# A change to a kernel

A Trainium2 kernel in Tile for eight cores. Each change is traced through the code before it is run; then its result is given, and at the end why.

## The inputs

From the reference program:

~~~python
D_MODEL = 2048
BATCH = 1
SEQ = 512
DEPTH = 1
HEAD_DIM = 128
MIX_W = D_MODEL
RET_HEADS = (MIX_W // 2) // HEAD_DIM
RET_W = RET_HEADS * HEAD_DIM
RET_CHUNK = 128
DSA_HEADS = (MIX_W // 2) // HEAD_DIM
DSA_KV_HEADS = 2
DSA_W = DSA_HEADS * HEAD_DIM
DSA_KV_W = DSA_KV_HEADS * HEAD_DIM
IDX_HEADS = 16
IDX_DIM = 64
TOPK_MAX = 256
Q_BLOCK = 128
D_FF = 4 * D_MODEL
N_MOD = 6
IN_SPLITS = (RET_W, RET_W, RET_W, RET_W,
             DSA_W, DSA_KV_W, DSA_KV_W,
             IDX_HEADS * IDX_DIM, IDX_DIM, IDX_HEADS)
IN_WIDTH = sum(IN_SPLITS)
EPS = 1e-6
kernel_name = "hybrid_retention_dsa_adaln_block"
_drawn_inputs = setup_float32
def setup_float32(seed: int = 0) -> dict:
    key = jax.random.key(0)
    ks = jax.random.split(key, 16)
    nrm = jax.random.normal
    f32 = jnp.float32
    return {
        "x": nrm(ks[0], (BATCH, SEQ, D_MODEL), f32),
        "c": nrm(ks[1], (BATCH, D_MODEL), f32),
        "w_ada": nrm(ks[2], (DEPTH, D_MODEL, N_MOD * D_MODEL), f32) * (0.5 * D_MODEL ** -0.5),
        "b_ada": nrm(ks[3], (DEPTH, N_MOD * D_MODEL), f32) * 0.01,
        "norm1_g": 1.0 + 0.02 * nrm(ks[4], (DEPTH, D_MODEL), f32),
        "norm2_g": 1.0 + 0.02 * nrm(ks[5], (DEPTH, D_MODEL), f32),
        "w_in": nrm(ks[6], (DEPTH, D_MODEL, IN_WIDTH), f32) * (D_MODEL ** -0.5),
        "ret_beta": 1.0 + 0.02 * nrm(ks[7], (DEPTH, RET_W), f32),
        "q_norm_g": 1.0 + 0.02 * nrm(ks[8], (DEPTH, HEAD_DIM), f32),
        "k_norm_g": 1.0 + 0.02 * nrm(ks[9], (DEPTH, HEAD_DIM), f32),
        "idx_k_norm_g": 1.0 + 0.02 * nrm(ks[10], (DEPTH, IDX_DIM), f32),
        "dsa_beta": 1.0 + 0.02 * nrm(ks[11], (DEPTH, DSA_W), f32),
        "w_out": nrm(ks[12], (DEPTH, MIX_W, D_MODEL), f32) * (MIX_W ** -0.5),
        "w_mlp1": nrm(ks[13], (DEPTH, D_MODEL, D_FF), f32) * (D_MODEL ** -0.5),
        "w_mlp2": nrm(ks[14], (DEPTH, D_FF, D_MODEL), f32) * (D_FF ** -0.5),
    }
def setup_float32(seed=0):
    import zlib
    import numpy as np
    out = dict(_drawn_inputs(seed))
    spreads = {}
    factors = {'b_ada': 3.281,
     'norm1_g': 8.0,
     'norm2_g': 21.226,
     'ret_beta': 36.558,
     'q_norm_g': 8.0,
     'k_norm_g': 8.0,
     'idx_k_norm_g': 8.0,
     'dsa_beta': 25.912}
    for name, (base, spread) in spreads.items():
        noise = np.random.default_rng([zlib.crc32(name.encode()), seed]).standard_normal(out[name].shape)
        drawn = base * np.exp(spread * noise) if base else spread * noise
        out[name] = __import__('jax').numpy.asarray(drawn.astype(out[name].dtype))
    for name, factor in factors.items():
        out[name] = (out[name] * factor).astype(out[name].dtype)
    return out
def setup_inputs():
    return {k: jnp.asarray(v).astype(jnp.bfloat16) for k, v in setup_float32(0).items()}
~~~

## The kernel

This version passes the check below. Parts that the changes do not touch are left out, as marked.

~~~python
import numpy as np
import ml_dtypes
from concourse import bass, mybir
BF = mybir.dt.bfloat16
F16 = mybir.dt.float16
F32 = mybir.dt.float32
OP = mybir.AluOpType
AF = mybir.ActivationFunctionType
AX = mybir.AxisListType
ENG = mybir.EngineType
EPS = 1e-6
NEG = -1e30
LOW = -3e38
A8 = ("core_a", "core_b", "hbm")
def input_shard_spec():
    return {
        "w_out": (None, None, A8),
        "w_mlp1": (None, None, A8),
        "w_mlp2": (None, None, A8),
    }
def _tables():
    f4, bf, f2 = np.float32, ml_dtypes.bfloat16, np.float16
# ... lines 23 to 74 left out
def kernel(tc, ins, outs):
# ... lines 76 to 93 left out
    ):
        def T(shape, dt, name, pool_=per):
            return pool_.tile(shape, dt, name=name)
        def acc(name="acc"):
            return psa.tile([128, 512], F32, name=name, tag="acc")
        def scp(name="scp", dt=F32):
            return pss.tile([128, 512], dt, name=name, tag="sc")
        def mps(name="mps", dt=F32):
            return psm.tile([128, 512], dt, name=name, tag="m")
        def view(base, off, shape, dt):
            n = int(np.prod(shape[1:])) * (2 if dt == F32 else 1)
            ap = base[:, off : off + n]
            ap = ap if dt == BF else ap.bitcast(dt)
            if len(shape) == 3:
                ap = ap.rearrange("p (a b) -> p a b", a=shape[1])
            return ap
        arena = T([128, 32768], BF, "arena")
        U = [T([128, 4096], BF, f"U{h}") for h in range(2)]
        wout = T([128, 16, 256], BF, "wout")
# ... lines 113 to 115 left out
        aAG = [[arena[:, o : o + 4096].rearrange("p (r f) -> p r f", r=8) for o in aoff[h]] for h in range(2)]
        slotAG = [arena[:, 16384 + 2048 * h : 18432 + 2048 * h].rearrange("p (r f) -> p r f", r=8) for h in range(2)]
        slot16 = [slotAG[h].bitcast(F16) for h in range(2)]
        yrAG = [arena[:, 24576 + 2048 * h : 26624 + 2048 * h].rearrange("p (r f) -> p r f", r=8) for h in range(2)]
        ydAG = [arena[:, 28672 + 2048 * h : 30720 + 2048 * h].rearrange("p (r f) -> p r f", r=8) for h in range(2)]
# ... lines 121 to 128 left out
        wi1t = [b1.tile([128, 3, 4, 128], BF, name=f"wi1_{q}", offset=3072 * q) for q in range(4)]
        wad = [b1.tile([128, 16, 256], BF, name=f"wad{i}", offset=12288 + 8192 * i) for i in range(2)]
        wi2 = [b2.tile([128, 16, 128], BF, name=f"wi2_{i}", offset=4096 * i) for i in range(4)]
        xg = b2.tile([128, 16, 512], BF, name="xg", offset=16384)
# ... lines 133 to 138 left out
        ) as cc:
            nsem = [0]
            def AG(out, in_, pat="R p f -> S p R f"):
                s = cc.sems[nsem[0]]
                nsem[0] += 1
                inc = cc.remote_dma_broadcast_einops(out, in_, remote_sem=s, repeat=pat)
                cc.wait_inc(s, inc, acquire=[out])
            def A2A(out, in_):
                s = cc.sems[nsem[0]]
                nsem[0] += 1
                inc = cc.remote_dma_broadcast_einops(out, in_, remote_sem=s, rearrange="R p S f -> S p R f")
                cc.wait_inc(s, inc, acquire=[out])
            def after(ins_, dep):
                tc.add_manual_dep(ins_.ins, dep.ins.name, mybir.DependencyInfo(mybir.DependencyClass.Sync, mybir.DependencyReason.DATA))
# ... lines 153 to 163 left out
            D = T([128, 512], F32, "D")
# ... lines 165 to 175 left out
            def load_ada(m, tile):
                return sp(out=tile[:], in_=wada[:, :, bass.ds(pid * 256 + m * 2048, 256)])
            def load_x(q):
                return sp(out=x[q], in_=xin[:, :, 512 * q : 512 * (q + 1)])
            def load_wi1(q):
                ks = slice(4 * q, 4 * q + 4)
                sp(out=wi1t[q][:, 0], in_=win[:, ks, bass.ds(pid * 128 + 5632, 128)])
                sp(out=wi1t[q][:, 1], in_=win[:, ks, bass.ds(soff, 128)])
                sp(out=wi1t[q][:, 2], in_=win[:, ks, bass.ds(pid * 128 + 4096, 128)])
            def load_wi2(i, kh):
                ks = slice(8 * kh, 8 * kh + 8)
                return sp(out=wi2[i][:, ks, :], in_=win[:, ks, bass.ds(pid * 128 + 1024 * i, 128)])
# ... lines 188 to 200 left out
            sgn, ff, f1, A1, A2, f6 = (pc[:, i : i + 1] for i in range(6))
            ones32 = T([128, 128], F32, "ones32")
            pool.memset(ones32[:], 1.0)
            onesb = T([128, 1], BF, "onesb")
            pool.memset(onesb[:], 1.0)
            onesD = T([128, 128], F32, "onesD")
            pool.memset(onesD[:], 1.0 / 128)
            epsc = T([128, 1], F32, "epsc")
            pool.memset(epsc[:], EPS)
# ... lines 210 to 213 left out
            pool.memset(mb[0][:], 0.0)
            id32 = T([128, 128], F32, "id32")
            idE = T([128, 128], F32, "idE")
            idA2 = T([128, 128], F32, "idA2")
            onesA = T([128, 128], F32, "onesA")
            warm = arena[:, 24576:25088]
            dve.memset(warm, 0.0)
            def warmup(n):
                ps = mps("warm")
                for _ in range(n):
                    pe.matmul(ps[:], warm[:, 0:128], warm, start=True, stop=True)
            warmup(13)
            cf = T([128, 16], F32, "cf")
            dve.tensor_scalar(cf[:], cc_raw[:], -80.0, None, op0=OP.max)
            ce = T([128, 16], F32, "ce")
            act.activation(ce[:], cf[:], AF.Exp, scale=-1.0)
            dve.tensor_scalar(ce[:], ce[:], 1.0, None, op0=OP.add)
            cr = T([128, 16], F32, "cr")
            dve.reciprocal(cr[:], ce[:])
# ... lines 233 to 247 left out
            def ada(m, wt_):
                ps = mps("adaps")
                for j in range(2):
                    for k in range(16):
                        pe.matmul(ps[:, 2 * j : 2 * j + 2], wt_[:, k, 128 * j : 128 * (j + 1)], chl[:, k, :], start=k == 0, stop=k == 15)
                sb = rot.tile([128, 4], F32, name="adasb", tag="adasb")
                dve.tensor_copy(sb[:], ps[:, 0:4])
                for j in range(2):
                    r_ = dve.scalar_tensor_tensor(mods[:, m, j : j + 1], sb[:, 2 * j : 2 * j + 1], cols[:, 16 + 6 * j + m : 17 + 6 * j + m], sb[:, 2 * j + 1 : 2 * j + 2], op0=OP.add, op1=OP.add)
                return r_
# ... lines 258 to 294 left out
            def squares(aa):
                for a in aa:
                    junk = view(arena, 20480, [128, 1024], BF).rearrange("p (q d) -> p q d", q=2)
                    act.activation(junk, x2d[:, a], AF.Square, accum_out=ssq[:, a : a + 1])
            def gram(q):
                for k in range(4 * q, 4 * q + 4):
                    for a in range(4):
                        xa = xT[:, k, 128 * a : 128 * (a + 1)]
                        pe.matmul(psG[:, 128 * a : 128 * (a + 1)], xa, xa, start=(k == 8 and a == 0), stop=(k == 15 and a == 3))
            wlo = [view(U[1], 2048 * c, [128, 16, 128], F16) for c in range(2)]
            wd = b1.tile([128, 16, 128], F16, name="wd", offset=28672)
# ... lines 306 to 313 left out
            def mm_sl(q):
                for k in range(4 * q, 4 * q + 4):
                    pe.matmul(p_sl[:], wlo[1][:, k, :], xT[:, k, :], start=k == 0, stop=k == 15)
            def mm_hi(q):
                for k in range(4 * q, 4 * q + 4):
                    pe.matmul(p_iq[:], whp[:, 2 * k, :], xT[:, k, :], start=k == 0, stop=False)
            def mm_lo(q):
                for k in range(4 * q, 4 * q + 4):
                    pe.matmul(p_iq[:], wlo[0][:, k, :], xT[:, k, :], start=False, stop=False)
            def mk_wd(q):
                for k in range(4 * q, 4 * q + 4):
                    dve.tensor_scalar(wd[:, k, :], wi1t[k // 4][:, 2, k % 4, :], gp[:, k : k + 1], None, op0=OP.mult)
            def mm_dq(q):
                for k in range(4 * q, 4 * q + 4):
                    pe.matmul(p_dq[:], wd[:, k, :], xT[:, k, :], start=k == 0, stop=False)
            def make_xg(q):
                for k in range(4 * q, 4 * q + 4):
                    dve.tensor_scalar(xg[:, k, :], xT[:, k, :], gp[:, k : k + 1], None, op0=OP.mult)
# ... lines 332 to 343 left out
            def biases(lo, blocks):
# ... lines 345 to 349 left out
                sb = rot.tile([128, 8], F32, name="biassb", tag="biassb")
# ... lines 351 to 353 left out
            def w1col(c):
                return lambda k: wi1t[k // 4][:, c, k % 4, :]
# ... lines 356 to 406 left out
            def fill(g, n):
                for _ in range(n):
                    if next(g, "end") == "end":
                        return
            slot_in = [view(arena, 256 * h, [128, 256], F16) for h in range(2)]
            a2aI = [view(U[0], 2048 + 768 * h, [128, 8, 48], F32) for h in range(2)]
            a2aQI = view(U[0], 3584, [128, 8, 32], F32)
            def own(ap):
                return ap.rearrange("p (b s j) -> p b s j", b=2, s=8)
            def tmp(name, bufs=2):
                return rot.tile([128, 256], F32, name=name, tag=name, bufs=bufs)
            class H:
                pass
            P = [H(), H()]
            def half(h):
                return slice(256 * h, 256 * (h + 1))
            def slot1a(h):
                o = P[h]
                o.vs = tmp("vs")
                dve.scalar_tensor_tensor(o.vs[:], rms_b[:, half(h)], bias[:, 1:2], p_sl[:, half(h)], op0=OP.mult, op1=OP.add)
                o.sq = tmp("sq")
                act.activation(o.sq[:], o.vs[:], AF.Square)
            def slot1c(h):
                pe.matmul(pss_[h][:, 0:256], idA2[:], rms2[:, half(h)], start=True, stop=False)
            def slot1b(h):
                pe.matmul(pss_[h][:, 0:256], onesA[:], P[h].sq[:], start=False, stop=True)
            def rs_of(ps):
                m2 = tmp("m2")
                act.activation(m2[:], ps[:, 0:256], AF.Ln)
                act.activation(m2[:], m2[:], AF.Exp, scale=-0.5)
                return m2
            def slot2(h):
                o = P[h]
                m2 = rs_of(pss_[h])
                sv = tmp("sv", 1)
                dve.scalar_tensor_tensor(sv[:], o.vs[:], sgn, m2[:], op0=OP.mult, op1=OP.mult)
                hi = rot.tile([128, 256], F16, name="hi", tag="hi", bufs=1)
                dve.tensor_copy(hi[:], sv[:])
                r_ = dve.scalar_tensor_tensor(slot_in[h], hi[:], f6, sv[:], op0=OP.mult, op1=OP.add)
                AG(slotAG[h], slot_in[h].bitcast(BF))
                return r_
            def add_bias(pp, c, i):
                dve.tensor_scalar(dg[:, i, :], id32[:], bias[:, c : c + 1], None, op0=OP.mult)
                pe.matmul(pp[:], dg[:, i, :], rms_b, start=False, stop=True)
            def add_bias16(pp, c, i):
                dve.tensor_scalar(dgb[:, i, :], idb, bias[:, c : c + 1], None, op0=OP.mult)
                pe.matmul(pp[:], dgb[:, i, :], rb16[:], start=False, stop=True)
            def dq1(h):
                o = P[h]
                sq = tmp("sq")
                act.activation(sq[:], p_dq[:, half(h)], AF.Square)
                o.psd = mps("msq_d")
                pe.matmul(o.psd[:, 0:256], idE[:], rms2[:, half(h)], start=True, stop=False)
                pe.matmul(o.psd[:, 0:256], onesD[:], sq[:], start=False, stop=True)
            def slot_copy(h):
                k16 = a2aI[h].bitcast(F16)
                act.copy(k16[:, :, 64:96].rearrange("p s (b j) -> p b s j", b=2), own(slot_in[h]))
            def iq_out(h):
                iv = a2aI[h][:, :, 0:32].rearrange("p s (b j) -> p b s j", b=2)
                r_ = act.copy(iv, own(p_iq[:, half(h)]))
                A2A(a2aO[h][:], a2aI[h])
                return r_
            def q_out(h):
                m2 = rs_of(P[h].psd)
                k16 = a2aQI.bitcast(F16)
                qv = k16[:, :, 32 * h : 32 * h + 32].rearrange("p s (b j) -> p b s j", b=2)
                for b in range(2):
                    ts = slice(256 * h + 128 * b, 256 * h + 128 * (b + 1))
                    r_ = dve.scalar_tensor_tensor(
                        qv[:, b], p_dq[:, ts].rearrange("p (s j) -> p s j", s=8), gqk[:], own(m2[:])[:, b], op0=OP.mult, op1=OP.mult)
                return r_
            slot1c(0)
            slot1c(1)
# ... lines 480 to 498 left out
            mk_wd(3)
            colps = scp("colps2", BF)
            pe.transpose(colps[:, 0:14], rowsC[:], idb[0:14, 0:14])
            colC = T([128, 14], F32, "colC")
# ... lines 503 to 509 left out
            xo = T([128, 2, 512], BF, "xo")
            sp(out=xo[:], in_=xT[:, bass.ds(pid * 2, 2), :])
            bulk = []
            def throttled(d, n=2):
                if len(bulk) >= n:
                    after(d, bulk[-n])
                bulk.append(d)
            def load_ada2(m, t_):
                for kh in range(2):
                    throttled(sp(out=t_[:, 8 * kh : 8 * kh + 8, :], in_=wada[:, 8 * kh : 8 * kh + 8, bass.ds(pid * 256 + m * 2048, 256)]))
            for i in range(1, 4):
                for kh in range(2):
                    d_ = load_wi2(i, kh)
                    if i == 1 and kh == 0:
                        after(d_, last)
                    throttled(d_)
            throttled(sp(out=tcs[:], in_=dcs[:, :]))
            throttled(sp(out=D[:], in_=dpd[bass.ds(pid, 1), :, :].rearrange("o p f -> p (o f)")))
            w1h = [None, None]
            w1in = ins["w_mlp1"][0].rearrange("(k p) c -> p k c", p=128)
            def load_w1(i):
                w1h[i] = b1.tile([128, 16, 512], BF, name=f"w1_{i}", offset=16384 * i)
                for kh in range(4):
                    throttled(sp(out=w1h[i][:, 4 * kh : 4 * kh + 4, :], in_=w1in[:, 4 * kh : 4 * kh + 4, 512 * i : 512 * (i + 1)]))
            def w1(k, f):
                return w1h[f // 4][:, k, 128 * (f % 4) : 128 * (f % 4 + 1)]
# ... lines 536 to 541 left out
            L = [view(arena, 22528 + 256 * h, [128, 128], F32) for h in range(2)]
            Z = [view(arena, 23040 + 256 * h, [128, 128], F32) for h in range(2)]
            pool.memset(orig[1][:, 192:256], LOW)
            def ik1(h):
                o = P[h]
                o.psk = mps("psk")
                for i, r in enumerate((4, 5, 6)):
                    pe.matmul(o.psk[:, 0:256], selik, slot16[h][:, r, :], start=i == 0, stop=i == 2)
                o.sq = tmp("sq")
                act.activation(o.sq[:], o.psk[:, 0:256], AF.Square)
# ... lines 552 to 558 left out
            def ik3(h):
                dve.scalar_tensor_tensor(ik[:, half(h)], P[h].psk[:, 0:256], idxg, P[h].rs[:], op0=OP.mult, op1=OP.mult)
# ... lines 561 to 569 left out
            def qq_copy():
                a16 = a2aQ[:].bitcast(F16)
                for h in range(2):
                    act.copy(qq[h], a16[:, :, 32 * h : 32 * h + 32].rearrange("p r (b j) -> p b r j", b=2))
            def hw2(h):
                dve.tensor_tensor(S32[h][:, :, 0:16], P[h].psw[:, 0:64].rearrange("p (a j) -> p a j", a=4), mask16.unsqueeze(1).to_broadcast([128, 4, 16]), op=OP.mult)
            def scores(b, name):
                h, bb, nk = b // 2, b % 2, 128 * (b + 1)
                r_ = []
                for e in range(2):
                    pr = slice(64 * e, 64 * e + 64)
                    psc = scp("psc")
                    pe.matmul(psc[:, 0:nk], iqq[h][pr, bb].rearrange("p r j -> p (r j)"), ik[pr, 0:nk], start=True, stop=True)
                    r = tmp("vs") if b == 1 else b2.tile([128, 512], F32, name=f"r{name}{e}", offset=4096 * (b % 2) + 2048 * e)
                    act.activation(r[:, 0:nk], psc[:, 0:nk], AF.Relu)
                    r_.append(r)
                return r_
            def wsum(b, r_, pscore, g0):
                h, bb = b // 2, b % 2
                w = 64 * (b + 1)
                for hf in range(2):
                    po = pscore[32 * (g0 + hf) : 32 * (g0 + hf) + 32, 0:w]
                    for e in range(2):
                        pe.matmul(po, S32[h][:, 2 * e + bb, :], r_[e][:, w * hf : w * (hf + 1)], start=e == 0, stop=(e == 1 and hf == 0))
                    if hf == 1:
                        pe.matmul(po[:, w - 128 : w], sel16, cbt[:], start=False, stop=True)
            def gen_sort(h):
                G, W = ((64, 128), (128, 256))[h]
# ... lines 598 to 612 left out
            def vtrans(h):
                for g in range(2):
                    ps = mps("vtp", F16)
                    for c in range(2):
                        pe.transpose(ps[:, 128 * c : 128 * (c + 1)], slot16[h][:, 2 + g, 128 * c : 128 * (c + 1)], id16)
                    act.copy(vg[g][:, 2 * h : 2 * h + 2, :], ps[:, 0:256].rearrange("p (c d) -> p c d", c=2))
            def gen_dsa(b):
                h, bb, nk = b // 2, b % 2, 128 * (b + 1)
                psl = scp("psl")
                for g in range(2):
                    q = qq[h][:, bb, 4 * g : 4 * g + 4, :].rearrange("p r j -> p (r j)")
                    for hh in range(h + 1):
                        lo, hi = 256 * hh, min(nk, 256 * (hh + 1))
                        pe.matmul(psl[64 * g : 64 * g + 64, lo:hi], q, slot16[hh][:, g, 0 : hi - lo], start=hh == 0, stop=False)
                if b == 0:
                    pe.matmul(psl[:, 0:128], rep[0], cbt[:], start=False, stop=True)
                else:
                    w = nk // 2
                    g0 = 2 if b == 3 else 0
                    for hf in range(2):
                        pe.matmul(psl[:, w * hf : w * (hf + 1)], rep[g0 + hf], mb[h][:, 0:w], start=False, stop=hf == 1)
                nmx = rot.tile([128, 1], F32, name="nmx", tag="nmx")
                dve.tensor_reduce(nmx[:], psl[:, 0:nk], axis=AX.X, op=OP.max, negate=True)
                p = view(arena, 23552 + 512 * (b % 2), [128, 512], F16)
                sm = rot.tile([128, 1], F32, name="sm", tag="sm")
                act.activation(p[:, 0:nk], psl[:, 0:nk], AF.Exp, bias=nmx[:], accum_out=sm[:])
                yield
                rs = rot.tile([128, 1], F32, name="rs", tag="rs")
                dve.reciprocal(rs[:], sm[:])
                dve.tensor_scalar(p[:, 0:nk], p[:, 0:nk], rs[:], None, op0=OP.mult)
                pst = mps("pst", F16)
                for c in range(b + 1):
                    pe.transpose(pst[:, 128 * c : 128 * (c + 1)], p[:, 128 * c : 128 * (c + 1)], id16)
                pT = rot.tile([128, 512], F16, name="pT", tag="pT")
                act.copy(pT[:, 0:nk], pst[:, 0:nk])
                yield
                pso = mps("pso")
                for g in range(2):
                    for c in range(b + 1):
                        pe.matmul(pso[:, 64 * g : 64 * g + 64], vg[g][:, c, :], pT[:, 128 * c + 64 * g : 128 * c + 64 * g + 64], start=c == 0, stop=c == b)
                dve.tensor_tensor(ydin[h][:, :, bb, :], pso[:, 0:128].rearrange("p (h j) -> p h j", h=8), dsab.unsqueeze(2).to_broadcast([128, 8, 16]), op=OP.mult)
                yield
            rot_qk = [view(arena, 3072 + 512 * i, [128, 512], BF) for i in range(2)]
            rv16 = [view(arena, 1024 + 512 * i, [128, 512], BF) for i in range(2)]
            def rotate1(i):
                pp = p_qk[i]
                add_bias16(pp, 3 + i, 1 + i)
                act.copy(rv16[i], pp[:])
            swb = [view(arena, 6656 + 512 * i, [128, 512], BF) for i in range(2)]
            def rotate2(i):
                ps = mps("swp")
                pe.matmul(ps[:], swapm, rv16[i], start=True, stop=True)
                act.copy(swb[i], ps[:])
            def rotate3(i):
                dve.tensor_tensor(rv16[i], rv16[i], cos, op=OP.mult)
                dve.tensor_tensor(swb[i], swb[i], sin, op=OP.mult)
                dve.tensor_tensor(rot_qk[i], rv16[i], swb[i], op=OP.add)
# ... lines 670 to 673 left out
            def bias_vg():
                for i in range(2):
                    dve.tensor_scalar(dgb[:, 3 + i, :], idb, bias[:, 5 + i : 6 + i], None, op0=OP.mult)
            pvg = [None] * 4
            def gen_vg():
                for a in range(4):
                    pvg[a] = acc(f"pvg{a}")
                    for k in range(16):
                        for i in range(2):
                            pe.matmul(pvg[a][:, 128 * i : 128 * (i + 1)], xg[:, k, 128 * a : 128 * (a + 1)], wi2[2 + i][:, k, :], start=(k == 0 and i == 0), stop=False)
                        if k % 2 == 1:
                            yield
                    pe.matmul(pvg[a][:, 0:256], rb16[:, 128 * a : 128 * (a + 1)], dgb[:, 3:5, :].rearrange("p a d -> p (a d)"), start=False, stop=True)
            def vg_out(a):
                act.activation(rv[:, a, :], pvg[a][:, 0:128], AF.Copy, scale=rstdc[:, a : a + 1])
                act.activation(sg[:, a, :], pvg[a][:, 128:256], AF.Copy, scale=rstdc[:, a : a + 1])
            def gate(h):
                lo = 256 * h
                sgf = sg.rearrange("p a d -> p (a d)")[:, lo : lo + 256]
                e_ = sge[:, lo : lo + 256]
                dve.tensor_scalar(e_, sgf, -80.0, None, op0=OP.max)
                act.activation(e_, e_, AF.Exp, scale=-1.0)
                act.activation(e_, e_, AF.Ln, bias=1.0)
                act.activation(e_, e_, AF.Exp, scale=-1.0)
                dve.tensor_tensor(sgf, sgf, e_, op=OP.mult)
            sS = [view(arena, 6656 + (0, 512, 896, 1152)[i], [128, 512 - 128 * i], BF) for i in range(4)]
            def ret_scores(i):
                N = 512 - 128 * i
                ps = scp("psS")
                pe.matmul(ps[:, 0:N], rot_qk[1][:, 128 * i : 128 * (i + 1)], rot_qk[0][:, 128 * i : 512], start=True, stop=True)
                dve.scalar_tensor_tensor(sS[i], ps[:, 0:N], rstdc[:, i : i + 1], D[:, 0:N], op0=OP.mult, op1=OP.mult)
            yrin = [T([128, 256], BF, f"yrin{h}") for h in range(2)]
            def gen_ret(j):
                pso = mps("pso_r")
                for i in range(j + 1):
                    pe.matmul(pso[:, 0:128], sS[i][:, 128 * (j - i) : 128 * (j - i + 1)], rv[:, i, :], start=i == 0, stop=i == j)
                st = rot.tile([128, 6], F32, name="st", tag="st")
                mv = rot.tile([128, 2], F32, name="mv", tag="mv")
                dve.bn_stats(st[:], pso[:, 0:128])
                dve.bn_aggr(mv[:], st[:])
                lr = rot.tile([128, 1], F32, name="lr", tag="lr")
                act.activation(lr[:], mv[:, 1:2], AF.Ln, bias=mse[:, j : j + 1])
                act.activation(lr[:], lr[:], AF.Exp, scale=-0.5)
                sgr = rot.tile([128, 128], F32, name="sgr", tag="sgr")
                act.activation(sgr[:], sg[:, j, :], AF.Copy, scale=lr[:])
                yield
                y = rot.tile([128, 128], BF, name="y", tag="y")
                dve.scalar_tensor_tensor(y[:], pso[:, 0:128], mv[:, 0:1], sgr[:], op0=OP.subtract, op1=OP.mult)
                pst = scp("pst_r", BF)
                pe.transpose(pst[:, 0:128], y[:], idb)
                act.activation(yrin[j // 2][:, 128 * (j % 2) : 128 * (j % 2 + 1)], pst[:, 0:128], AF.Copy, scale=retb)
                if j % 2 == 1:
                    AG(yrAG[j // 2], yrin[j // 2][:])
                yield
            mse = T([128, 4], F32, "mse")
            ik1(0)
            mm_dq(0)
            ik2(0)
# ... lines 732 to 735 left out
            ik1(1)
            psA = acc("pscoreA")
            r1 = scores(1, "a")
            mm_dq(2)
            ik2(1)
            wsum(1, r1, psA, 0)
            act.copy(orig[0][0:64, 0:128], psA[0:64, 0:128])
            g_sA = gen_sort(0)
            hw1(1)
# ... lines 745 to 747 left out
            wsc2 = b1.tile([128, 16, 256], BF, name="wsc2", offset=16384)
            wsh2 = b1.tile([128, 16, 256], BF, name="wsh2", offset=24576)
# ... lines 750 to 777 left out
            rotate1(1)
            d0, d1 = gen_dsa(0), gen_dsa(1)
            fill(d0, 1)
            fill(d1, 1)
            biases(5, [lambda k, i=i: wi2[i][:, k, :] for i in (2, 3)])
            rotate2(0)
            rotate2(1)
            ada(2, wad2)
            wg2 = arena[:, 8192:12288].rearrange("p (k c) -> p k c", k=16)
            load_ada2(5, wg2)
            load_w1(0)
            bias_vg()
            g_vg = gen_vg()
            fill(g_vg, 3)
            fill(d0, 1)
            fill(d1, 1)
            vtrans(1)
            fill(g_vg, 6)
            rotate3(0)
            rotate3(1)
            vg_out(0)
            fill(d0, 1)
            fill(d1, 1)
            AG(ydAG[0], ydin[0][:].rearrange("p h b j -> p (h b j)"))
            fill(g_vg, 9)
            vg_out(1)
            ret_scores(0)
            ret_scores(1)
            gate(0)
            rr = [gen_ret(j) for j in range(4)]
            r2 = scores(2, "b")
            ada(4, wsc2)
            fill(rr[0], 1)
            fill(rr[1], 1)
            psB = acc("pscoreB")
            wsum(2, r2, psB, 0)
            act.copy(orig[1][0:64, 0:192], psB[0:64, 0:192])
            fill(rr[0], 1)
            fill(rr[1], 1)
            ada(3, wsh2)
            AG(sh2AG[:], mods[:, 3, :])
            load_w1(1)
            ada(5, wg2)
            gate1 = mods[:, 2, :]
            g2s = T([128, 2], F32, "g2s")
            dve.scalar_tensor_tensor(g2s[:], mods[:, 4, :], 1.0, colC[:, 12:14], op0=OP.add, op1=OP.mult)
            g_sB = gen_sort(1)
            w2c = [None] * 4
            def load_w2():
                for i in range(4):
                    w2c[i] = b2.tile([128, 16, 256], BF, name=f"w2_{i}", offset=8192 * i)
                    for kh in range(2):
                        throttled(sp(out=w2c[i][:, 8 * kh : 8 * kh + 8, :], in_=w2in[:, 16 * i + 8 * kh : 16 * i + 8 * kh + 8, :]))
            def w2(k):
                return w2c[k // 16][:, k % 16, :]
            x1 = T([128, 2, 512], BF, "x1")
            rstd2 = [T([128, 2], F32, f"rstd2{h}") for h in range(2)]
            rms2b = [T([128, 256], F32, f"rms2b{h}") for h in range(2)]
            pm = [None, None]
            def wout_part(h, first, last_, rhs, k0):
                if first:
                    pm[h] = acc("pm")
                for j in range(2):
                    for k in range(8):
                        pe.matmul(pm[h][:, 256 * j : 256 * (j + 1)], wout[:, k0 + k, 128 * j : 128 * (j + 1)], rhs[:, k], start=(first and j == 0 and k == 0), stop=(last_ and j == 1 and k == 7))
            def wout_a(h):
                wout_part(h, h == 1, h == 0, yrAG[h], 0)
            def wout_b(h):
                wout_part(h, h == 0, h == 1, ydAG[h].rearrange("p c (h b j) -> p h b c j", h=8, b=2), 8)
            def resid(h):
                hs = half(h)
                u = rot.tile([128, 2, 256], BF, name="u", tag="vs")
                sq = rot.tile([128, 2, 256], BF, name="sqx", tag="sq")
                for j in range(2):
                    dve.scalar_tensor_tensor(x1[:, j, hs], pm[h][:, 256 * j : 256 * (j + 1)], gate1[:, j : j + 1], xo[:, j, hs], op0=OP.mult, op1=OP.add)
                    act.activation(sq[:, j, :], x1[:, j, hs], AF.Square)
                    dve.tensor_scalar(u[:, j, :], x1[:, j, hs], g2s[:, j : j + 1], None, op0=OP.mult)
                AG(uAG[h], u[:].rearrange("p j t -> p (j t)"))
                ps = mps("ssqp")
                for t in range(2):
                    for j in range(2):
                        pe.matmul(ps[:, t : t + 1], sq[:, j, 128 * t : 128 * (t + 1)], onesb[:], start=j == 0, stop=j == 1)
                si = T([128, 2], F32, f"ssqi{h}")
                dve.tensor_copy(si[:], ps[:, 0:2])
                AG(ssqAG[h][:], si[:])
            def norm_x1(h):
                m = T([128, 2], F32, f"m{h}")
                dve.tensor_reduce(m[:], ssqAG[h][:].rearrange("p r t -> p t r"), axis=AX.X, op=OP.add)
                dve.tensor_scalar(m[:], m[:], 1.0 / 2048, EPS, op0=OP.mult, op1=OP.add)
                dve.reciprocal(rstd2[h][:], m[:])
                ln = T([128, 2], F32, f"ln{h}")
                act.activation(ln[:], m[:], AF.Ln)
                act.activation(ln[:], ln[:], AF.Exp, scale=0.5)
                ps = mps("rms2p")
                for t in range(2):
                    dve.tensor_scalar(dg[:, 2 * h + t, :], id32[:], ln[:, t : t + 1], None, op0=OP.mult)
                    pe.matmul(ps[:, 128 * t : 128 * (t + 1)], ones32[:], dg[:, 2 * h + t, :], start=True, stop=True)
                act.copy(rms2b[h][:], ps[:, 0:256])
            x1t = T([128, 4, 256], BF, "x1t")
            def x1_tok(h):
                for t in range(2 * h, 2 * h + 2):
                    ps = scp("x1tp", BF)
                    for j in range(2):
                        pe.transpose(ps[:, 128 * j : 128 * (j + 1)], x1[:, j, 128 * t : 128 * (t + 1)], idb)
                    act.copy(x1t[:, t, :], ps[:, 0:256])
            b2c = T([128, 8], F32, "b2c")
            def mlp1(h, f, ain):
                pz = acc("pz")
                for k in range(16):
                    pe.matmul(pz[:, 0:256], w1(k, f), uAG[h][:, k // 2, 256 * (k % 2) : 256 * (k % 2 + 1)], start=k == 0, stop=k == 15)
                zz = rot.tile([128, 256], F32, name="zz", tag="m2")
                dve.scalar_tensor_tensor(zz[:], rms2b[h][:], b2c[:, f : f + 1], pz[:, 0:256], op0=OP.mult, op1=OP.add)
                dve.scalar_tensor_tensor(ain[:, f % 2, :], zz[:], 0.0, zz[:], op0=OP.max, op1=OP.mult)
            def mlp1_half(h, hook=None):
                for c in range(4):
                    ain = rot.tile([128, 2, 256], BF, name="ain", tag="ain", bufs=3)
                    for i in range(2):
                        mlp1(h, 2 * c + i, ain)
                        if hook:
                            hook(2 * c + i)
                    AG(aAG[h][c], ain[:].rearrange("p i t -> p (i t)"))
            g2b = T([128, 256], F32, "g2b")
            def gen_mlp2(h, t):
                py = acc("py")
                for c in range(4):
                    for r in range(8):
                        for i in range(2):
                            pe.matmul(py[:, 0:256], aAG[h][c][:, r, 256 * i + 128 * t : 256 * i + 128 * (t + 1)], w2(8 * r + 2 * c + i), start=(c, r, i) == (0, 0, 0), stop=(c, r, i) == (3, 7, 1))
                        if r % 4 == 3:
                            yield
                o1 = rot.tile([128, 256], F32, name="o1", tag="m2")
                dve.scalar_tensor_tensor(o1[:], py[:, 0:256], rstd2[h][:, t : t + 1], g2b[:], op0=OP.mult, op1=OP.mult)
                ob = rot.tile([128, 256], BF, name="ob", tag="ob")
                dve.tensor_tensor(ob[:], o1[:], x1t[:, 2 * h + t, :], op=OP.add)
                AG(outAG[h][t], ob[:])
                r0 = 256 * h + 128 * t
                nc.sync.dma_start(out=outs[0][0, r0 : r0 + 128, :].rearrange("p (r f) -> p r f", r=8), in_=outAG[h][t])
            wout_b(0)
            r3 = scores(3, "c")
            wsum(3, r3, psB, 2)
            act.copy(orig[1][64:128, :], psB[64:128, 0:256])
            wout_a(0)
            resid(0)
            sh2 = T([128, 16], BF, "sh2")
            dve.tensor_copy(sh2[:], sh2AG[:].rearrange("p r j -> p (r j)"))
            def b2_half(lo):
                ps = mps("psb2")
                for f in range(4):
                    for k in range(16):
                        pe.matmul(ps[:, f : f + 1], w1(k, lo + f), sh2[:, k : k + 1], start=k == 0, stop=k == 15)
                dve.tensor_copy(b2c[:, lo : lo + 4], ps[:, 0:4])
            b2_half(0)
            x1_tok(0)
            psg = mps("psg")
            for i in range(2):
                dve.tensor_scalar(dg[:, i, :], id32[:], mods[:, 5, i : i + 1], None, op0=OP.mult)
                pe.matmul(psg[:, 128 * i : 128 * (i + 1)], ones32[:], dg[:, i, :], start=True, stop=True)
            act.copy(g2b[:], psg[:, 0:256])
            fill(g_sB, 1)
            fill(g_vg, 4)
            fill(g_sB, 1)
            norm_x1(0)
            d2, d3 = gen_dsa(2), gen_dsa(3)
            def hook(f):
                if f == 0:
                    b2_half(4)
                    fill(g_vg, 5)
                    vg_out(2)
                    fill(g_sB, 2)
                elif f == 1:
                    fill(g_vg, 99)
                    vg_out(3)
                    gate(1)
                    for i in range(2, 4):
                        ret_scores(i)
                    fill(g_sB, 2)
                elif f == 2:
                    load_w2()
                    fill(rr[2], 1)
                    fill(rr[3], 1)
                    fill(g_sB, 2)
                elif f == 3:
                    fill(rr[2], 1)
                    fill(rr[3], 1)
                    fill(g_sB, 2)
                elif f == 4:
                    wout_a(1)
                    fill(g_sB, 2)
                else:
                    fill(g_sB, 3)
            mlp1_half(0, hook)
            g20 = gen_mlp2(0, 0)
            fill(g_sB, 99)
            fill(d2, 1)
            fill(d3, 1)
            fill(g20, 2)
            fill(d2, 1)
            fill(d3, 1)
            fill(g20, 2)
            fill(d2, 1)
            fill(d3, 1)
            AG(ydAG[1], ydin[1][:].rearrange("p h b j -> p (h b j)"))
            fill(g20, 99)
            wout_b(1)
            resid(1)
            g21 = gen_mlp2(0, 1)
            fill(g21, 5)
            x1_tok(1)
            norm_x1(1)
            fill(g21, 99)
            mlp1_half(1)
            for t in range(2):
                fill(gen_mlp2(1, t), 99)
~~~

## The check

Each version is built for the chip and then run in the instruction-level simulator with its race detector on. The run must end, and the outputs must be finite and agree with the reference within bounds. A version can fail by a data race, a semaphore race, a deadlock, NaN or inf, wrong values, a read of memory that it has not written, or a refusal by the build. The simulator fills memory that was never written with NaN and refuses most reads of bytes that still belong to an earlier tile. Tile gives a tile its slot at its first write; tiles of one tag take their slots in the order in which the code first writes them, while other ready work may be reordered; a deadlock over slots is found when the kernel is built.

## Change 1, to the kernel above

~~~diff
--- before.py
+++ after.py
@@ -203,7 +203,7 @@
             pool.memset(ones32[:], 1.0)
             onesb = T([128, 1], BF, "onesb")
             pool.memset(onesb[:], 1.0)
-            onesD = T([128, 128], F32, "onesD")
+            onesD = T([128, 128], BF, "onesD")
             pool.memset(onesD[:], 1.0 / 128)
             epsc = T([128, 1], F32, "epsc")
             pool.memset(epsc[:], EPS)
@@ -215,7 +215,7 @@
             id32 = T([128, 128], F32, "id32")
             idE = T([128, 128], F32, "idE")
             idA2 = T([128, 128], F32, "idA2")
-            onesA = T([128, 128], F32, "onesA")
+            onesA = T([128, 128], BF, "onesA")
             warm = arena[:, 24576:25088]
             dve.memset(warm, 0.0)
             def warmup(n):
@@ -424,12 +424,12 @@
                 o = P[h]
                 o.vs = tmp("vs")
                 dve.scalar_tensor_tensor(o.vs[:], rms_b[:, half(h)], bias[:, 1:2], p_sl[:, half(h)], op0=OP.mult, op1=OP.add)
-                o.sq = tmp("sq")
-                act.activation(o.sq[:], o.vs[:], AF.Square)
+                o.sq = rot.tile([128, 2, 256], BF, name="sqb", tag="sq")[:, 0, :]
+                act.activation(o.sq, o.vs[:], AF.Square)
             def slot1c(h):
                 pe.matmul(pss_[h][:, 0:256], idA2[:], rms2[:, half(h)], start=True, stop=False)
             def slot1b(h):
-                pe.matmul(pss_[h][:, 0:256], onesA[:], P[h].sq[:], start=False, stop=True)
+                pe.matmul(pss_[h][:, 0:256], onesA[:], P[h].sq, start=False, stop=True)
             def rs_of(ps):
                 m2 = tmp("m2")
                 act.activation(m2[:], ps[:, 0:256], AF.Ln)
@@ -453,11 +453,11 @@
                 pe.matmul(pp[:], dgb[:, i, :], rb16[:], start=False, stop=True)
             def dq1(h):
                 o = P[h]
-                sq = tmp("sq")
-                act.activation(sq[:], p_dq[:, half(h)], AF.Square)
+                sq = rot.tile([128, 2, 256], BF, name="sqb", tag="sq")[:, 0, :]
+                act.activation(sq, p_dq[:, half(h)], AF.Square)
                 o.psd = mps("msq_d")
                 pe.matmul(o.psd[:, 0:256], idE[:], rms2[:, half(h)], start=True, stop=False)
-                pe.matmul(o.psd[:, 0:256], onesD[:], sq[:], start=False, stop=True)
+                pe.matmul(o.psd[:, 0:256], onesD[:], sq, start=False, stop=True)
             def slot_copy(h):
                 k16 = a2aI[h].bitcast(F16)
                 act.copy(k16[:, :, 64:96].rearrange("p s (b j) -> p b s j", b=2), own(slot_in[h]))
@@ -510,7 +510,7 @@
             xo = T([128, 2, 512], BF, "xo")
             sp(out=xo[:], in_=xT[:, bass.ds(pid * 2, 2), :])
             bulk = []
-            def throttled(d, n=2):
+            def throttled(d, n=3):
                 if len(bulk) >= n:
                     after(d, bulk[-n])
                 bulk.append(d)
@@ -640,6 +640,7 @@
                 rs = rot.tile([128, 1], F32, name="rs", tag="rs")
                 dve.reciprocal(rs[:], sm[:])
                 dve.tensor_scalar(p[:, 0:nk], p[:, 0:nk], rs[:], None, op0=OP.mult)
+                yield
                 pst = mps("pst", F16)
                 for c in range(b + 1):
                     pe.transpose(pst[:, 128 * c : 128 * (c + 1)], p[:, 128 * c : 128 * (c + 1)], id16)
@@ -687,15 +688,17 @@
             def vg_out(a):
                 act.activation(rv[:, a, :], pvg[a][:, 0:128], AF.Copy, scale=rstdc[:, a : a + 1])
                 act.activation(sg[:, a, :], pvg[a][:, 128:256], AF.Copy, scale=rstdc[:, a : a + 1])
-            def gate(h):
+            def gate(h, st):
                 lo = 256 * h
                 sgf = sg.rearrange("p a d -> p (a d)")[:, lo : lo + 256]
                 e_ = sge[:, lo : lo + 256]
-                dve.tensor_scalar(e_, sgf, -80.0, None, op0=OP.max)
-                act.activation(e_, e_, AF.Exp, scale=-1.0)
-                act.activation(e_, e_, AF.Ln, bias=1.0)
-                act.activation(e_, e_, AF.Exp, scale=-1.0)
-                dve.tensor_tensor(sgf, sgf, e_, op=OP.mult)
+                if st == 0:
+                    dve.tensor_scalar(e_, sgf, -80.0, None, op0=OP.max)
+                    act.activation(e_, e_, AF.Exp, scale=-1.0)
+                    act.activation(e_, e_, AF.Ln, bias=1.0)
+                    act.activation(e_, e_, AF.Exp, scale=-1.0)
+                else:
+                    dve.tensor_tensor(sgf, sgf, e_, op=OP.mult)
             sS = [view(arena, 6656 + (0, 512, 896, 1152)[i], [128, 512 - 128 * i], BF) for i in range(4)]
             def ret_scores(i):
                 N = 512 - 128 * i
@@ -719,12 +722,27 @@
                 yield
                 y = rot.tile([128, 128], BF, name="y", tag="y")
                 dve.scalar_tensor_tensor(y[:], pso[:, 0:128], mv[:, 0:1], sgr[:], op0=OP.subtract, op1=OP.mult)
+                yield
                 pst = scp("pst_r", BF)
                 pe.transpose(pst[:, 0:128], y[:], idb)
                 act.activation(yrin[j // 2][:, 128 * (j % 2) : 128 * (j % 2 + 1)], pst[:, 0:128], AF.Copy, scale=retb)
                 if j % 2 == 1:
                     AG(yrAG[j // 2], yrin[j // 2][:])
                 yield
+            x1 = T([128, 2, 512], BF, "x1")
+            rstd2 = [T([128, 2], F32, f"rstd2{h}") for h in range(2)]
+            rms2b = [T([128, 256], F32, f"rms2b{h}") for h in range(2)]
+            pm = [None, None]
+            def wout_part(h, first, last_, rhs, k0):
+                if first:
+                    pm[h] = acc("pm")
+                for j in range(2):
+                    for k in range(8):
+                        pe.matmul(pm[h][:, 256 * j : 256 * (j + 1)], wout[:, k0 + k, 128 * j : 128 * (j + 1)], rhs[:, k], start=(first and j == 0 and k == 0), stop=(last_ and j == 1 and k == 7))
+            def wout_a(h):
+                wout_part(h, h == 1, h == 0, yrAG[h], 0)
+            def wout_b(h):
+                wout_part(h, h == 0, h == 1, ydAG[h].rearrange("p c (h b j) -> p h b c j", h=8, b=2), 8)
             mse = T([128, 4], F32, "mse")
             ik1(0)
             mm_dq(0)
@@ -789,8 +807,8 @@
             bias_vg()
             g_vg = gen_vg()
             fill(g_vg, 3)
-            fill(d0, 1)
-            fill(d1, 1)
+            fill(d0, 2)
+            fill(d1, 2)
             vtrans(1)
             fill(g_vg, 6)
             rotate3(0)
@@ -801,22 +819,27 @@
             AG(ydAG[0], ydin[0][:].rearrange("p h b j -> p (h b j)"))
             fill(g_vg, 9)
             vg_out(1)
+            gate(0, 0)
             ret_scores(0)
             ret_scores(1)
-            gate(0)
             rr = [gen_ret(j) for j in range(4)]
             r2 = scores(2, "b")
-            ada(4, wsc2)
+            gate(0, 1)
             fill(rr[0], 1)
             fill(rr[1], 1)
+            wout_b(0)
             psB = acc("pscoreB")
             wsum(2, r2, psB, 0)
+            fill(rr[0], 2)
+            fill(rr[1], 2)
             act.copy(orig[1][0:64, 0:192], psB[0:64, 0:192])
-            fill(rr[0], 1)
-            fill(rr[1], 1)
+            r3 = scores(3, "c")
+            ada(4, wsc2)
             ada(3, wsh2)
             AG(sh2AG[:], mods[:, 3, :])
             load_w1(1)
+            wsum(3, r3, psB, 2)
+            act.copy(orig[1][64:128, :], psB[64:128, 0:256])
             ada(5, wg2)
             gate1 = mods[:, 2, :]
             g2s = T([128, 2], F32, "g2s")
@@ -830,20 +853,6 @@
                         throttled(sp(out=w2c[i][:, 8 * kh : 8 * kh + 8, :], in_=w2in[:, 16 * i + 8 * kh : 16 * i + 8 * kh + 8, :]))
             def w2(k):
                 return w2c[k // 16][:, k % 16, :]
-            x1 = T([128, 2, 512], BF, "x1")
-            rstd2 = [T([128, 2], F32, f"rstd2{h}") for h in range(2)]
-            rms2b = [T([128, 256], F32, f"rms2b{h}") for h in range(2)]
-            pm = [None, None]
-            def wout_part(h, first, last_, rhs, k0):
-                if first:
-                    pm[h] = acc("pm")
-                for j in range(2):
-                    for k in range(8):
-                        pe.matmul(pm[h][:, 256 * j : 256 * (j + 1)], wout[:, k0 + k, 128 * j : 128 * (j + 1)], rhs[:, k], start=(first and j == 0 and k == 0), stop=(last_ and j == 1 and k == 7))
-            def wout_a(h):
-                wout_part(h, h == 1, h == 0, yrAG[h], 0)
-            def wout_b(h):
-                wout_part(h, h == 0, h == 1, ydAG[h].rearrange("p c (h b j) -> p h b c j", h=8, b=2), 8)
             def resid(h):
                 hs = half(h)
                 u = rot.tile([128, 2, 256], BF, name="u", tag="vs")
@@ -868,7 +877,7 @@
                 ln = T([128, 2], F32, f"ln{h}")
                 act.activation(ln[:], m[:], AF.Ln)
                 act.activation(ln[:], ln[:], AF.Exp, scale=0.5)
-                ps = mps("rms2p")
+                ps = scp("rms2p")
                 for t in range(2):
                     dve.tensor_scalar(dg[:, 2 * h + t, :], id32[:], ln[:, t : t + 1], None, op0=OP.mult)
                     pe.matmul(ps[:, 128 * t : 128 * (t + 1)], ones32[:], dg[:, 2 * h + t, :], start=True, stop=True)
@@ -881,21 +890,25 @@
                         pe.transpose(ps[:, 128 * j : 128 * (j + 1)], x1[:, j, 128 * t : 128 * (t + 1)], idb)
                     act.copy(x1t[:, t, :], ps[:, 0:256])
             b2c = T([128, 8], F32, "b2c")
-            def mlp1(h, f, ain):
+            def mlp1_mm(h, f):
                 pz = acc("pz")
                 for k in range(16):
                     pe.matmul(pz[:, 0:256], w1(k, f), uAG[h][:, k // 2, 256 * (k % 2) : 256 * (k % 2 + 1)], start=k == 0, stop=k == 15)
+                return pz
+            def mlp1_out(h, f, pz, ain):
                 zz = rot.tile([128, 256], F32, name="zz", tag="m2")
                 dve.scalar_tensor_tensor(zz[:], rms2b[h][:], b2c[:, f : f + 1], pz[:, 0:256], op0=OP.mult, op1=OP.add)
                 dve.scalar_tensor_tensor(ain[:, f % 2, :], zz[:], 0.0, zz[:], op0=OP.max, op1=OP.mult)
-            def mlp1_half(h, hook=None):
-                for c in range(4):
-                    ain = rot.tile([128, 2, 256], BF, name="ain", tag="ain", bufs=3)
-                    for i in range(2):
-                        mlp1(h, 2 * c + i, ain)
-                        if hook:
-                            hook(2 * c + i)
-                    AG(aAG[h][c], ain[:].rearrange("p i t -> p (i t)"))
+                if f % 2 == 1:
+                    AG(aAG[h][f // 2], ain[:].rearrange("p i t -> p (i t)"))
+            def mlp1_half(h, hook):
+                for f in range(8):
+                    if f % 2 == 0:
+                        ain = rot.tile([128, 2, 256], BF, name="ain", tag="ain", bufs=3)
+                    pz = mlp1_mm(h, f)
+                    hook(f, 0)
+                    mlp1_out(h, f, pz, ain)
+                    hook(f, 1)
             g2b = T([128, 256], F32, "g2b")
             def gen_mlp2(h, t):
                 py = acc("py")
@@ -912,11 +925,9 @@
                 AG(outAG[h][t], ob[:])
                 r0 = 256 * h + 128 * t
                 nc.sync.dma_start(out=outs[0][0, r0 : r0 + 128, :].rearrange("p (r f) -> p r f", r=8), in_=outAG[h][t])
-            wout_b(0)
-            r3 = scores(3, "c")
-            wsum(3, r3, psB, 2)
-            act.copy(orig[1][64:128, :], psB[64:128, 0:256])
+            fill(g_sB, 1)
             wout_a(0)
+            fill(g_sB, 2)
             resid(0)
             sh2 = T([128, 16], BF, "sh2")
             dve.tensor_copy(sh2[:], sh2AG[:].rearrange("p r j -> p (r j)"))
@@ -926,65 +937,71 @@
                     for k in range(16):
                         pe.matmul(ps[:, f : f + 1], w1(k, lo + f), sh2[:, k : k + 1], start=k == 0, stop=k == 15)
                 dve.tensor_copy(b2c[:, lo : lo + 4], ps[:, 0:4])
+            fill(g_vg, 99)
+            vg_out(2)
+            vg_out(3)
+            gate(1, 0)
             b2_half(0)
-            x1_tok(0)
-            psg = mps("psg")
-            for i in range(2):
-                dve.tensor_scalar(dg[:, i, :], id32[:], mods[:, 5, i : i + 1], None, op0=OP.mult)
-                pe.matmul(psg[:, 128 * i : 128 * (i + 1)], ones32[:], dg[:, i, :], start=True, stop=True)
-            act.copy(g2b[:], psg[:, 0:256])
-            fill(g_sB, 1)
-            fill(g_vg, 4)
-            fill(g_sB, 1)
-            norm_x1(0)
+            for i in range(2, 4):
+                ret_scores(i)
+            gate(1, 1)
+            fill(g_sB, 2)
+            fill(rr[2], 1)
+            fill(rr[3], 1)
             d2, d3 = gen_dsa(2), gen_dsa(3)
-            def hook(f):
-                if f == 0:
-                    b2_half(4)
-                    fill(g_vg, 5)
-                    vg_out(2)
+            def hookA(f, st):
+                if st == 0:
+                    if f == 0:
+                        norm_x1(0)
+                    elif f == 1:
+                        fill(rr[2], 1)
+                        fill(rr[3], 1)
+                    elif f == 2:
+                        fill(rr[2], 1)
+                        fill(rr[3], 1)
+                        load_w2()
+                    elif f == 3:
+                        b2_half(4)
+                    elif f == 4:
+                        wout_a(1)
+                    elif f == 5:
+                        x1_tok(0)
+                    elif f == 6:
+                        psg = mps("psg")
+                        for i in range(2):
+                            dve.tensor_scalar(dg[:, i, :], id32[:], mods[:, 5, i : i + 1], None, op0=OP.mult)
+                            pe.matmul(psg[:, 128 * i : 128 * (i + 1)], ones32[:], dg[:, i, :], start=True, stop=True)
+                        act.copy(g2b[:], psg[:, 0:256])
+                else:
                     fill(g_sB, 2)
-                elif f == 1:
-                    fill(g_vg, 99)
-                    vg_out(3)
-                    gate(1)
-                    for i in range(2, 4):
-                        ret_scores(i)
-                    fill(g_sB, 2)
-                elif f == 2:
-                    load_w2()
-                    fill(rr[2], 1)
-                    fill(rr[3], 1)
-                    fill(g_sB, 2)
-                elif f == 3:
-                    fill(rr[2], 1)
-                    fill(rr[3], 1)
-                    fill(g_sB, 2)
-                elif f == 4:
-                    wout_a(1)
-                    fill(g_sB, 2)
-                else:
-                    fill(g_sB, 3)
-            mlp1_half(0, hook)
+            mlp1_half(0, hookA)
             g20 = gen_mlp2(0, 0)
             fill(g_sB, 99)
+            fill(g20, 1)
             fill(d2, 1)
             fill(d3, 1)
             fill(g20, 2)
             fill(d2, 1)
             fill(d3, 1)
-            fill(g20, 2)
+            fill(g20, 1)
+            fill(d2, 1)
+            fill(d3, 1)
+            fill(g20, 1)
             fill(d2, 1)
             fill(d3, 1)
             AG(ydAG[1], ydin[1][:].rearrange("p h b j -> p (h b j)"))
             fill(g20, 99)
+            g21 = gen_mlp2(0, 1)
+            fill(g21, 3)
             wout_b(1)
+            fill(g21, 1)
             resid(1)
-            g21 = gen_mlp2(0, 1)
-            fill(g21, 5)
+            fill(g21, 3)
             x1_tok(1)
-            norm_x1(1)
             fill(g21, 99)
-            mlp1_half(1)
+            def hookB(f, st):
+                if f == 0 and st == 0:
+                    norm_x1(1)
+            mlp1_half(1, hookB)
             for t in range(2):
                 fill(gen_mlp2(1, t), 99)
~~~

### Trace

1. Hunks in diff order.
   - `onesD`, `onesA` become BF.
   - `slot1a` and `dq1`: the square goes to a BF view `[:, 0, :]` of a `[128, 2, 256]` tile, tag "sq"; `slot1b` drops `[:]`.
   - `throttled`: n 2 to 3.
   - `gen_dsa`: a fourth yield, before `pst`.
   - `gate(h, st)`: split in two.
   - `gen_ret`: a third yield, before `pst_r` (tag "sc").
   - `x1`, `rstd2`, `rms2b`, `pm` and the `wout_*` functions move up.
   - Main flow: `wout_b(0)`, `scores(3)`, both `wsum` calls and `ada(4)` are reordered.
   - `norm_x1`: `rms2p` moves from tag "m" to "sc".
   - `mlp1` splits into `mlp1_mm` and `mlp1_out`, with hooks after each.
   - Tail: `g_vg` is drained early; `hookA`, `hookB` and the `g20`/`g21` fills change.

2. Low-precision squares. A `[128, 2, 256]` BF tile takes 1024 bytes per partition, the same as `tmp("sq")` in F32. `resid` already uses this shape under this tag without `bufs`, so the slot size and call form are established. `o.sq` is now an AP, and `slot1b` passes it without `[:]`, so the types agree. `ik1` later rebinds `o.sq` to an F32 tile. Each changed matmul has both operands BF: `onesA[:], P[h].sq` and `onesD[:], sq`. The preceding `idA2` and `idE` matmuls stay F32 on both sides; every product lands in F32 PSUM, and start/stop are unchanged.

3. Is another matmul left with BF weights and F32 data? `ik1` still writes `act.activation(o.sq[:], o.psk[:, 0:256], AF.Square)` to F32, and its consumer `ik2` is left out. Which ones matrix `ik2` uses is not visible. The writer of `onesA` is also left out. These stay open.

4. Do BF squares cost too much accuracy? 1/128 is a power of two and exact in BF. One square has a rounding error of about 0.2% rms; averaging 128 gives about 2e-4, halved by the −0.5 power to about 1e-4. A logit near 200 moves by about 0.02. The index key is normalised again in `ik1`/`ik3` from F32 squares, so the top-k choice does not take a per-token scale from `slot2`. Small.

5. `throttled` with n=3. It only moves a manual dependency from `bulk[-2]` to `bulk[-3]`, and edges still point backwards. `load_w1(1)` at bytes 16384 to 32768 of `b1` overlies `wsc2` and `wsh2`; both `ada(4, wsc2)` and `ada(3, wsh2)` are still written before it. No reader of the old weights follows the load.

6. `gen_dsa` counts. Four yields now: after Exp, after scaling, after `pT`, after `ydin`. `d0`: 1 + 2 + 1 = 4, so `ydin[0]` is written before `AG(ydAG[0]...)`. `d2`, `d3`: four single fills each, the last just before `AG(ydAG[1]...)`. `p` sits at 23552 + 512*(b%2), so each pair is disjoint across the new pause. No short fill.

7. `gen_ret` counts. `rr[0]`, `rr[1]`: 1 then 2, three stages, so `AG(yrAG[0])` is emitted before `wout_a(0)`. `rr[2]`, `rr[3]`: one before the MLP, one at f=1, one at f=2; `AG(yrAG[1])` precedes `wout_a(1)` at f=4. All stages run.

8. Does holding `pso_r` across more code block tag "m"? For `rr[0]`/`rr[1]` only `wout_b(0)` (acc) and `psB` (acc) lie between stages, and `ada(4)` is moved after. For `rr[2]`/`rr[3]` the code between holds `pz` (acc), `norm_x1(0)`, now on "sc", and sort steps whose body is left out. By data, release needs only `y`, built from `mv`, `sgr` and `pso`, and the printed code listed above takes no "m" tile, so no later "m" tile is needed to free an earlier one.

9. Accumulators. After 3+6+9 = 18 `g_vg` resumptions, eight yields per a, `pvg[2]` is open with k=0..3 done. Then `pm[0]` and `psB` are first written: three live. The old code also had `pvg[2]`, `psB` and `pm[0]` live together. By `fill(g_vg, 99)`, `psB` was copied by `act.copy(orig[1][64:128, :], ...)` and `pm[0]` read by `resid(0)`, so `pvg[3]` can take a slot. At f=4 `pz` and `pm[1]` are live; later `pm[1]` and `py` of `g21`. At most three in this stretch.

10. PSUM flags of `pm[0]`: `wout_b(0)` starts only at j=0, k=0 and `wout_a(0)` stops at j=1, k=7. The Trainium skill's PSUM page says the first matmul clears written-bits over its whole bank; j=1 then overwrites and later k add. Other groups use other tiles, hence other banks. Closed.

11. `gate`. `gate(0, 0)` follows `vg_out(0)` and `vg_out(1)`; `gate(0, 1)` precedes stage 1 of `rr[0]`, which reads `sg`. `gate(1, 0)` follows `vg_out(2)` and `vg_out(3)`; `gate(1, 1)` precedes `fill(rr[2], 1)`. Each half is complete before use.

12. `scores(3)` earlier. Its `r` tiles sit at bytes 4096 and 6144 of `b2`, over `wi2_1`; `gen_vg` reads only `wi2[2 + i]` from 8192 up and `xg` from 16384. `psB` rows 64 to 127 are written by `wsum(3, r3, psB, 2)` and copied before the first `fill(g_sB, 1)`. The sort meets a complete `orig[1]`.

13. `load_w2` at f=2 covers bytes 0 to 32768 of `b2`, over `xg` and `wi2`. `fill(g_vg, 99)` now stands well before it, so every reader is an earlier access.

14. MLP writers. `mlp1_out(0, 0)` reads `rms2b[0]`, written by `norm_x1(0)` in `hook(0, 0)` just before. f=4 reads `b2c[:, 4]`, from `b2_half(4)` at f=3. f=7 writes `ain[:, 1]` and sends chunk 3. For h=1, `hookB` calls `norm_x1(1)` at f=0, st=0. `g2b` (f=6) and `x1t` (f=5) precede the end of `g20`. No unwritten read.

15. Could the earlier `AG(aAG[0][c])` overwrite live arena data? Offsets `aoff` are left out. The arena users moved include `ret_scores(2..3)` and stage 1 of `rr[2..3]`, and both now precede chunk 0 at f=1. `wout_a(1)` is still at f=4, and `AG` carries `acquire=[out]`. The send moves past no reader.

16. `g20`: eight yields; 1+2+1+1 = 5, then 99. `g21`: 3+1+3 = 7, then 99. `wout_b(1)` follows `AG(ydAG[1])`, and `resid(1)` precedes `x1_tok(1)` and `norm_x1(1)`. Consistent.

17. Weighing. No printed line yields a race, cycle, short generator or missing writer. The riskiest new access is `rms2b[h]` in `mlp1_out`, closed by `norm_x1(0)` in `hookA` and `norm_x1(1)` in `hookB` at f=0, st=0. What remains is the unseen use of the BF ones matrices, which could make the build refuse a mixed matmul. The forecast is a pass.

Verdict before the run: it passes the check (chance of passing: 69 in 100).

### Result

The version passed the check.

## Why change 1 passed

A near version deadlocked:

~~~text
concourse.bass_interp.DeadlockException: Deadlock detected!
Tile rms2p_1674 (needed by I-1676, InstMatmult from kernel.py::883) is waiting for a slot of tag 'm' of pool 'psm' (bufs=2); all of that tag's slots are held by pso_r_1622, pso_r_1635.
If the tiles on a line above must be live at the same time, raise bufs= for their tag or give some of them another tag.
Core 0, ins I-1678, InstMatmult from kernel.py::883 deadlocked waiting for instruction I-1676, InstMatmult from kernel.py::883 to start in instruction I-1678
Core 0, ins I-1679, InstTensorCopy from kernel.py::884 deadlocked waiting for instruction I-1676, InstMatmult from kernel.py::883 to complete in instruction I-1679
[cut]
~~~

From that version to this one:

~~~diff
--- before.py
+++ after.py
@@ -878,5 +878,5 @@
                 act.activation(ln[:], m[:], AF.Ln)
                 act.activation(ln[:], ln[:], AF.Exp, scale=0.5)
-                ps = mps("rms2p")
+                ps = scp("rms2p")
                 for t in range(2):
                     dve.tensor_scalar(dg[:, 2 * h + t, :], id32[:], ln[:, t : t + 1], None, op0=OP.mult)
~~~

The place most easily broken is `norm_x1(0)`, which `hookA` now runs at f=0, st=0. By then `fill(rr[2], 1)` and `fill(rr[3], 1)` have each opened a `pso = mps("pso_r")`. Neither tile has had its last read: that is `dve.scalar_tensor_tensor(y[:], pso[:, 0:128], ...)`, emitted only at f=1. The message gives tag 'm' `bufs=2`, so both slots are held.

The line that keeps it right is `ps = scp("rms2p")`, which takes the tile from tag "sc". In the printed lines, the last "sc" tiles written before it, `psS` of `ret_scores(2)` and `ret_scores(3)`, are read out into `sS` beforehand; the sort steps between are left out.

The near version differs only in `ps = mps("rms2p")`. Its message says rms2p_1674 waits for a slot of 'm' held by pso_r_1622 and pso_r_1635; I-1679, the copy out, waits for I-1676. The rest of the cycle is not named. Likely it is this: `mlp1_out(0, 0)` needs `rms2b[0]` from that copy, and the `y` operations that would free the slots come after it in the code.

The deciding rule, from the message and the code: a tile must not need a slot whose holders are freed only by work that must wait for that tile's own reader, by data or behind a waiting instruction on an engine whose order is fixed. The old order ran `norm_x1(0)` before `rr[2]` and `rr[3]` opened, which protected `mps("rms2p")` there.

The trace in hindsight. The forecast was right. Step 8 decided it: it compares the open `pso_r` tiles with "`norm_x1(0)`, now on "sc"". It never counts that both 'm' slots are taken at that point, nor says that `mps` there would close a cycle, so the risk was closed only in part. Step 17 named `rms2b[h]` as riskiest instead; its order does hold.

Recounted and holding: 18 `g_vg` resumptions, four `gen_dsa` stages, three `gen_ret` stages, and 5 and 7 early fills of eight yields.

Step 3 rested on left-out lines (`ik2`, the writer of `onesA`), step 8 on the sort body, step 15 on `aoff`; step 4's logit near 200 was a guess. The pass settles these doubts for the simulator check; the chip is not run.

To carry over. When a change moves a function that takes a PSUM tile between two stages of generators, count the open tiles of its tag against `bufs`. Then check whether the operations that free them must wait for a reader of the new tile, by data or behind a waiting instruction on an engine whose order is fixed.
